# A change to a kernel

A Trainium2 kernel in raw Bass. Each change is traced through the code before it is run; then its result is given, and at the end why.

## The inputs

From the reference program:

~~~python
D_MODEL = 1024
BATCH = 1
SEQ = 512
DEPTH = 2
HEAD_DIM = 64
ROT_DIM = HEAD_DIM // 4
ROPE_THETA = 500000.0
NORM_EPS = 1e-6
Q_BLOCK = 128
D_FF = 2816
SB_HEADS = 4
NSA_HEADS = 8
NSA_GROUPS = 2
NSA_HPG = NSA_HEADS // NSA_GROUPS
NSA_CMP_LEN = 32
NSA_CMP_STRIDE = 16
NSA_CMP_HIDDEN = 2 * HEAD_DIM
NSA_SEL_LEN = 64
NSA_SEL_N = 16
NSA_WINDOW = 512
NSA_FORCED_SCORE = 1.0e4
DSA_HEADS = 4
DSA_IDX_HEADS = 8
DSA_IDX_DIM = 32
DSA_IDX_ROT = DSA_IDX_DIM // 4
DSA_TOPK = 256
SB_W = SB_HEADS * HEAD_DIM
NSA_QW = NSA_HEADS * HEAD_DIM
NSA_KVW = NSA_GROUPS * HEAD_DIM
DSA_QW = DSA_HEADS * HEAD_DIM
IN_WIDTHS = (SB_W, SB_W, SB_W,
             NSA_QW, NSA_KVW, NSA_KVW, NSA_KVW, NSA_KVW, NSA_KVW, NSA_KVW, 3 * NSA_HEADS,
             DSA_QW, HEAD_DIM, HEAD_DIM, DSA_IDX_HEADS * DSA_IDX_DIM, DSA_IDX_DIM, DSA_IDX_HEADS)
D_IN = sum(IN_WIDTHS)
DEPTH_2 = 1
HEADS_PER_GROUP = 8
DILATED_GROUPS = ((128, 1), (512, 4), (2048, 16))
N_GROUPS = len(DILATED_GROUPS)
def setup_inputs(seed=0):
    out = dict(first_inputs(seed))
    for name, value in second_inputs(seed + 1).items():
        if name != "x":
            out[name + "_2"] = value
    return out
def setup_inputs(seed=0):
    import zlib
    import numpy as np
    out = dict(_drawn_inputs(seed))
    spreads = {}
    factors = {'ffn1_norm': 2.922,
     'nsa_q_norm': 8.0,
     'nsa_k_norm': 8.0,
     'dsa_q_norm': 8.0,
     'dsa_k_norm': 8.0,
     'ffn2_norm': 4.012,
     'b_glu_2': 24.033,
     'b_conv_ln_2': 24.805,
     'rel_bias_table_2': 8.0,
     'g_pre_mix_2': 8.0,
     'b_dw_2': 31.689,
     'g_conv_ln_2': 8.0,
     'b_conv_out_2': 37.349,
     'g_post_mix_2': 8.0,
     'g_pre_ffn_2': 7.27,
     'g_post_ffn_2': 8.0}
    for name, (base, spread) in spreads.items():
        noise = np.random.default_rng([zlib.crc32(name.encode()), seed]).standard_normal(out[name].shape)
        drawn = base * np.exp(spread * noise) if base else spread * noise
        out[name] = jnp.asarray(drawn.astype(out[name].dtype))
    for name, factor in factors.items():
        out[name] = (out[name] * factor).astype(out[name].dtype)
    return out
~~~

## The kernel

This version passes the check below. Parts that the changes do not touch are left out, as marked.

~~~python
import math
import itertools
from contextlib import ExitStack
import numpy as np
import concourse.bass as bass
from concourse import mybir
P = 128
F32 = mybir.dt.float32
F32R = mybir.dt.float32r
ALU = mybir.AluOpType
ACT = mybir.ActivationFunctionType
AX = mybir.AxisListType
D, S, L = 1024, 512, 2
KD = D // P
# ... lines 15 to 20 left out
UNIT = 8 * P
SLOTS = 4
AHEAD = 3
GATE_UNITS, GATE_SLOTS = 16, 2
FFN_UNITS = 2 * FT + KD * 3
HD, G, SB_H = 64, 2, 4
STRIDE, NC = 16, 32
IDX_D = 32
# ... lines 29 to 31 left out
NG, NH2, CW = 3, 8, 31
CU = S + CW - 1
BW = 640
B2_WIDTHS = dict(b_value=KD, b_gate=KD, b_dw=KD, w_dw=KD * CW, g_ln=KD, b_ln=KD, b_conv_out=KD, g_post_mix=KD, g_post_ffn=KD)
B2 = {n: (sum(list(B2_WIDTHS.values())[:i]), w) for i, (n, w) in enumerate(B2_WIDTHS.items())}
B2_COLS = sum(B2_WIDTHS.values())
SBUF_END = 229344
class Place:
    def __init__(self, nc, start):
        self.nc, self.at, self.most = nc, start, start
    def tensor(self, name, cols, dtype=F32):
        t = self.nc.alloc_sbuf_tensor_at(name, [P, cols], dtype, offset=self.at)
        self.at += -(-cols * 4 // 32) * 32
        assert self.at <= 229368, (name, self.at)
        return t
def program(nc, A, out, layers=L, dumps=()):
    n_units = A["units"].shape[0]
    fixed = Place(nc, 16512)
# ... lines 50 to 52 left out
    h_hi = fixed.tensor("h_hi", KD * S, F32R)
    h_lo = fixed.tensor("h_lo", KD * S, F32R)
    raw = [fixed.tensor(f"unit_raw{s}", UNIT) for s in range(SLOTS)]
    w_hi, w_lo = [], []
    for i in range(SLOTS):
        if i == GATE_SLOTS:
            w_idle_at = fixed.at
        w_hi.append(fixed.tensor(f"unit_hi{i}", UNIT, F32R))
        w_lo.append(fixed.tensor(f"unit_lo{i}", UNIT, F32R))
    cst = fixed.tensor("constants", A["constants"].shape[1])
    gains = fixed.tensor("gains", A["gains"].shape[1])
# ... lines 64 to 69 stand in the diff
    ident, ones = cst[:, 0:P], cst[:, P:2 * P]
    inv_d_sq = cst[:, 2 * P:3 * P]
    inv_d = inv_d_sq[:, 0:1]
    arena = fixed.at
# ... lines 74 to 83 left out
    o_lo = part3.tensor("o_lo", KD * S, F32R)
    m_hi = part3.tensor("m_hi", KD * S, F32R)
    m_lo = part3.tensor("m_lo", KD * S, F32R)
# ... lines 87 to 119 left out
    cmp_t, gate_z = idle.tensor("cmp_t", 256), idle.tensor("gate_z", S)
# ... lines 121 to 146 left out
    b2 = nc.alloc_sbuf_tensor_at("block2_columns", [P, B2_COLS], F32, offset=SBUF_END - B2_COLS * 4)
# ... lines 148 to 152 left out
    u_conv = blk.tensor("u_conv", KD * CU)
    merge = Place(nc, blk.at)
    m_lo2 = merge.tensor("m_lo2", KD * S, F32R)
    ya = nc.alloc_sbuf_tensor_at("ya", [P, KD * S], F32, offset=merge.at)
    m_hi2 = merge.tensor("m_hi2", KD * S, F32R)
    c_hi_at = merge.at
# ... lines 159 to 165 stand in the diff
    o_hi2 = split_o.tensor("o_hi2", 4 * S, F32R)
    v2 = blk.tensor("v2", TB * NG * 512)
    qk = [blk.tensor(f"qk{i}", 6 * S) for i in range(2)]
# ... lines 169 to 173 left out
    y_mix = nc.alloc_sbuf_tensor_at("y_mix", [P, KD * S], F32, offset=c_hi_at)
    x_kept = nc.dram_tensor("x_kept", (P, KD * S), F32, kind="Internal").ap()
    gates_kept = nc.dram_tensor("gates_kept", (GATE_UNITS, P, S), F32, kind="Internal").ap()
    bias_once = nc.dram_tensor("bias_once", (NG * NH2, BW), F32, kind="Internal").ap()
    bias_dram = nc.dram_tensor("bias_rows", (NG * NH2, P * BW), F32, kind="Internal").ap()
    def bc(name, i):
        return b2[:, B2[name][0] + i:B2[name][0] + i + 1]
    def tile(t, k, n=S):
        return t[:, k * n:(k + 1) * n]
    bank = [nc.alloc_psum_tensor(f"bank{i}", [P, S], F32) for i in range(8)]
# ... lines 184 to 188 left out
    unit_hi, unit_lo, unit_used = sem("unit_hi_done"), sem("unit_lo_done"), sem("unit_used")
    arrived, released = sem("arrived"), sem("released")
    passed = sem("passed")
    gate_sent = sem("gate_sent")
    stored, x_final, x_final_pool = sem("stored"), sem("x_final"), sem("x_final_pool")
    bias_made, bias_stored = sem("bias_made"), sem("bias_stored")
    bias_in = [sem(f"bias_in{i}") for i in range(2)]
    s = {}
    for n in ("gains_in bias_tab_in bias_mm bias_out_a bias_out_v glu qk_out o_out conv job_parts mean centred c_norm c_val c_hi c_lo ya_out x_post y_norm "
              "sq_summed stat_sum stat_std stat_rs stat_diag rstd h_f32 h_hi h_lo "
              "dve_step x_val x_hi x_lo pad sb_out v_out t_out turned roped small_out hid cmp_mm cmp_keys cmp_turned mixer_in zn head_sum head_std gates vcb_zero x_sent x_back gate_z ab_scaled sig_in0 sig_in1 "
              "job_red job_sc job_exp job_tr job_pv pt_out ring_in ring_out o_part gate up sig_ab rs_out hid_n hid_tr split_hi split_lo coef cmp_scaled sb_z sb_sp sb_c sb_w sb_o sb_d sb_zm sb_abs sb_e sb_ln idx_acc "
              "cmp_exp cmp_sub merged_o o_hi o_lo o_tr sig branches part_sum m_val m_hi m_lo "
              "silu prod act_hi act_lo x_new sq zeroed ssq_add").split():
        s[n] = sem(n)
# ... lines 204 to 206 left out
    def fence(e, f):
        e.drain().then_inc(arrived, 1)
        if e is nc.gpsimd:
            e.wait_ge(arrived, 4 * f + 4)
            e.sem_inc(passed, 1)
# ... lines 212 to 214 left out
        e.sem_inc(passed, 1)
    def split_hi(act, r, u):
        act.wait_ge(raw_full[u % SLOTS], 16 * (r + u // SLOTS + 1))
        if not isinstance(r, int) or r * SLOTS + u >= SLOTS:
            act.wait_ge(unit_used, SLOTS * r + u - (SLOTS - 1) + 1)
        nc.scalar.activation(w_hi[u % SLOTS][:], raw[u % SLOTS][:], ACT.Copy).then_inc(unit_hi, 1)
    def split_lo(dve, r, u):
        dve.wait_ge(unit_hi, SLOTS * r + u + 1)
        nc.vector.tensor_tensor(w_lo[u % SLOTS][:], raw[u % SLOTS][:], w_hi[u % SLOTS][:].bitcast(F32),
                                ALU.subtract).then_inc(unit_lo, 1)
    def three(out_ap, w_h, w_l, r_h, r_l, first, last):
        nc.tensor.matmul(out_ap, w_h, r_h, start=first, stop=False)
        nc.tensor.matmul(out_ap, w_h, r_l, start=False, stop=False)
        return nc.tensor.matmul(out_ap, w_l, r_h, start=False, stop=last)
    def unit_product(pe, r, u, dst, hi, lo, k0=0, n=8, first=True, last=True, late=None, each=None):
        pe.wait_ge(unit_lo, SLOTS * r + u + 1)
        for k in range(n):
            w = slice(k * P, (k + 1) * P)
            if late is not None and k == n - 1:
                pe.wait_ge(late, n)
            if each is not None:
                pe.wait_ge(each, k + 1)
            mm = three(dst, w_hi[u % SLOTS][:, w], w_lo[u % SLOTS][:, w], tile(hi, k0 + k), tile(lo, k0 + k),
                       first and k == 0, last and k == n - 1)
        mm.then_inc(unit_used, 1)
    SPREAD_AT = 5
    def unit_part(pe, r, u, dst, first, end):
        if first == 0:
            pe.wait_ge(unit_lo, SLOTS * r + u + 1)
        for k in range(first, end):
            w = slice(k * P, (k + 1) * P)
            mm = three(dst[:], w_hi[u % SLOTS][:, w], w_lo[u % SLOTS][:, w], tile(h_hi, k), tile(h_lo, k), k == 0, k == KD - 1)
        if end == KD:
            mm.then_inc(unit_used, 1)
# ... lines 249 to 255 left out
    def sum_pe(pe):
        pe.wait_ge(consts_loaded, 16)
        for b in range(TB):
            mm = nc.tensor.matmul(bank[7][:, b:b + 1], ssq[:, b * P:(b + 1) * P], inv_d, start=True, stop=True)
        mm.then_inc(s["stat_sum"], 1)
# ... lines 261 to 275 left out
    def stats_dve(dve, use):
        dve.wait_ge(s["stat_std"], use + 1)
        nc.vector.reciprocal(tiny[:, 4:4 + TB], tiny[:, 0:TB]).then_inc(s["stat_rs"], 1)
        dve.wait_ge(s["stat_rs"], use + 1)
        for b in range(TB):
            nc.vector.tensor_scalar(diag[:, b * P:(b + 1) * P], ident, tiny[:, 4 + b:5 + b], None,
                                    ALU.mult).then_inc(s["stat_diag"], 1)
        dve.wait_ge(s["rstd"], use + 1)
    def scaled_hi(act, xk, hk, gain):
        nc.scalar.activation(hk, xk, ACT.Copy, scale=gain).then_inc(s["h_hi"], 1)
# ... lines 286 to 289 left out
    def ffn_pe(pe, f, r, post=False):
# ... lines 291 to 336 left out
    def ffn_act(act, f, r, g=None, last=False):
# ... lines 338 to 363 left out
    def ffn_dve(dve, f, r, g=None, last=False):
# ... lines 365 to 369 left out
        dve.sem_inc(s["x_new"], 2)
# ... lines 371 to 420 left out
            nc.gpsimd.tensor_tensor(ssq[:], ssq[:], sq[m % 2][:], ALU.add).then_inc(s["ssq_add"], 1)
# ... lines 422 to 424 left out
    def natural_unit(pe, r, u, banks, k0, nk, cols, first, last, read=None):
# ... lines 426 to 603 left out
    def mix1_dve(dve, f, r):
# ... lines 605 to 643 left out
        for u in range(32):
# ... lines 645 to 667 left out
            for c in range(3):
                for pair, at in enumerate((14, 15)):
# ... lines 670 to 675 left out
                    for b in blocks:
                        last = normalise(4 * c + b, zn[b], every, n, gn[:, c * 512:c * 512 + n * HD],
                                         cos16[:, b * 16:(b + 1) * 16], sin16[:, b * 16:(b + 1) * 16])
                        if c == 2:
                            link(last)
                            last = rope(zn[b][:, 128:512], every, 12, IDX_D, 4, cos8[:, b * 8:(b + 1) * 8], sin8[:, b * 8:(b + 1) * 8])
# ... lines 682 to 732 left out
        b, at = divmod(q, JOBS)
        uses = [("turn", *tile_of(q))] if tile_of(q) else []
# ... lines 735 to 757 left out
    gate_pieces, gate_end, at = {}, {0: -1}, 24 + GATE_FIRST
# ... lines 759 to 790 left out
    def mix2_pe(pe, f, r):
# ... lines 792 to 807 left out
        def turn(n, kb):
            pe.wait_ge(s["job_exp"], 4 * n + 4)
            dst = ring(("turn", n, kb))
            for c in range(4):
                mm = nc.tensor.transpose(dst[:, c * P:(c + 1) * P], prob[n % 2][:, c * S + kb * P:c * S + (kb + 1) * P], ident)
            mm.then_inc(s["ring_in"], 1)
# ... lines 814 to 840 left out
        def index(b, h):
            n, rows = (b + 1) * P, slice(32 * (h % 4), 32 * (h % 4) + 32)
            nc.tensor.matmul(ring(("index", b, h))[:, 0:n], heads_t[rows, (9 + h // 4) * S + b * P:(9 + h // 4) * S + (b + 1) * P],
                             heads_t[rows, 11 * S:11 * S + n], start=True, stop=True).then_inc(s["ring_in"], 1)
# ... lines 845 to 955 left out
            nc.scalar.activation(qk_hi_tile(t), tile(heads_t, t), ACT.Copy).then_inc(s["split_hi"], 1)
# ... lines 957 to 971 left out
                src = arrives(("turn", *tile_of(q)))
# ... lines 973 to 1099 left out
                dve.sem_inc(s["o_out"], 1)
# ... lines 1101 to 1122 left out
            nc.vector.tensor_tensor(tile(qk_lo, t), tile(heads_t, t), qk_hi_tile(t).bitcast(F32), ALU.subtract).then_inc(s["split_lo"], 1)
        dve.wait_ge(s["split_hi"], 10)
        nc.vector.tensor_tensor(kc_lo[:], kc_t[:], kc_hi[:].bitcast(F32), ALU.subtract).then_inc(s["split_lo"], 1)
# ... lines 1126 to 1181 left out
    def mix3_act(act, f, r, gn_col, l):
        def gates_in(m):
            if m == 0:
                act.wait_ge(gate_sent, 16 * GATE_UNITS * l + 16 * GATE_UNITS)
            act.dma_start(sig_ab[m % 2][:].rearrange("p (e t) -> p e t", e=2),
                          gates_kept[2 * m:2 * m + 2].rearrange("e p t -> p e t")).then_inc(s[f"sig_in{m % 2}"], 16)
# ... lines 1188 to 1208 left out
            nc.scalar.activation(tile(m_hi, m), val[0][:], ACT.Copy).then_inc(s["m_hi"], 1)
# ... lines 1210 to 1229 left out
        dve.sem_inc(s["x_new"], 2)
# ... lines 1231 to 1233 left out
            nc.vector.tensor_tensor(tile(o_lo, t), tile(o_t, t), tile(o_hi, t).bitcast(F32), ALU.subtract).then_inc(s["o_lo"], 1)
# ... lines 1235 to 1250 left out
            nc.vector.tensor_tensor(sig_c[m % 3][:], sig_c[m % 3][:], branch_bank(m, 2)[:], ALU.mult).then_inc(s["branches"], 1)
# ... lines 1252 to 1254 left out
            nc.vector.tensor_tensor(val[0][:], part[0][:], sig_c[m % 3][:], ALU.add).then_inc(s["m_val"], 1)
            dve.wait_ge(s["m_hi"], m + 1)
            nc.vector.tensor_tensor(tile(m_lo, m), val[0][:], tile(m_hi, m).bitcast(F32), ALU.subtract).then_inc(s["m_lo"], 1)
# ... lines 1258 to 1266 left out
                nc.vector.tensor_tensor(x[:, a], x[:, a], bank[3 + t % 2][:], ALU.add).then_inc(s["x_new"], 1)
# ... lines 1268 to 1272 left out
    def bias_rows_pe(pe):
        pe.wait_ge(s["bias_tab_in"], 32)
        for g in range(NG):
# ... lines 1276 to 1278 left out
            nc.tensor.matmul(bank[2 * g + 1][0:NH2, 0:P], lhs, hot[:, 512:BW], start=True, stop=True).then_inc(s["bias_mm"], 1)
    def bias_loads_act(act):
        act.dma_start(bias_tab[0:33, :], A["bias_table"]).then_inc(s["bias_tab_in"], 16)
        act.dma_start(one_hot[0:33, :], A["bias_one_hot"]).then_inc(s["bias_tab_in"], 16)
    def bias_rows_act(act):
        for g in range(NG):
            act.wait_ge(s["bias_mm"], g + 1)
            row = bias_row[0:NH2, g * BW:(g + 1) * BW]
            nc.scalar.activation(row[:, 0:512], bank[2 * g][0:NH2, :], ACT.Copy)
            nc.scalar.activation(row[:, 512:BW], bank[2 * g + 1][0:NH2, 0:P], ACT.Copy).then_inc(s["bias_out_a"], 1)
    def bias_rows_pool(pool):
        for g in range(NG):
            pool.wait_ge(s["bias_out_a"], g + 1)
            pool.dma_start(bias_once[g * NH2:(g + 1) * NH2], bias_row[0:NH2, g * BW:(g + 1) * BW]).then_inc(bias_made, 16)
    def bias_copies_pool(pool, l):
        n = NG * NH2 // L
        pool.wait_ge(bias_made, 16 * NG)
        rows = bias_once[bass.ds(n * l, n)].unsqueeze(1).to_broadcast([n, P, BW])
# ... lines 1297 to 1302 stand in the diff
    def job2(n):
        return n // 8, n // 4, n % 4
    def qk_tile(p, h, i):
        return slice(64 * (h % 2), 64 * (h % 2) + 64), qk[p % 2], i * S
    def blk1_pe(pe, f, r):
        pe.wait_ge(s["h_lo"], 2)
# ... lines 1309 to 1368 left out
        def slot(p, t):
            if 0 <= t - 2 < 8:
                pv(8 * p + t - 2)
            if t < 8:
                sc(8 * p + t)
            if 0 <= t - 1 < 8:
                tr(8 * p + t - 1)
        for p in range(PAIRS):
            for i in range(6):
                u = 28 + 6 * p + i
                pe.wait_ge(s["v_out"], 3 * TB)
                if 6 * p + i >= 2:
                    pe.wait_ge(s["qk_out"], 6 * p + i - 1)
                pe.wait_ge(unit_lo, SLOTS * r + u + 1)
                for k in range(KD):
                    w = slice(k * P, (k + 1) * P)
                    mm = three(bank[i % 2][:], w_hi[u % SLOTS][:, w], w_lo[u % SLOTS][:, w], tile(h_hi, k), tile(h_lo, k),
                               k == 0, k == KD - 1)
                    if k == 3 and p > 0:
                        slot(p - 1, 2 * i)
# ... lines 1389 to 1396 stand in the diff
        stats_act(act, 0, eps_col[:, 0:1])
        for u in range(12):
            split_hi(act, r, u + AHEAD)
            if u >= 8:
                act.wait_ge(unit_used, SLOTS * r + u + 1 + 1)
                for k in (2 * u - 16, 2 * u - 15):
                    act.wait_ge(s["h_f32"], k + 1)
                    nc.scalar.activation(tile(h_hi, k), val[k % 2][:], ACT.Copy).then_inc(s["h_hi"], 1)
            if u % 4 == 3:
                g = u // 4
                act.wait_ge(s["stat_rs"], 1)
                act.wait_ge(unit_used, SLOTS * r + u + 1 + 1)
# ... lines 1409 to 1412 left out
        for u in range(12, 28):
            c, j = divmod(u - 12, 2)
            split_hi(act, r, u + AHEAD)
            if j == 1:
                act.wait_ge(unit_used, SLOTS * r + u + 1 + 1)
# ... lines 1418 to 1420 left out
        def slot(p, t):
            if not 1 <= t <= 8:
                return
            n = 8 * p + t - 1
            b = n % 4
            (c0, c1, c2), width = spans(b)
            act.wait_ge(s["job_red"], n + 1)
            if n >= 1:
                act.wait_ge(s["job_tr"], n)
            nc.scalar.activation(prob2[:, 0:width], neg_s2[:, 0:width], ACT.Exp, scale=-1.0, bias=neg_m2[:, n:n + 1],
                                 accum_out=den2[:, n:n + 1]).then_inc(s["job_exp"], 1)
            act.wait_ge(s["job_tr"], n + 1)
            if n >= 1:
                act.wait_ge(s["job_pv"], n)
            for g, (at, w) in enumerate((c0, c1, c2)):
                a = nc.scalar.activation(prob_t2[:, at:at + w], bank[5 + g][:, 0:w], ACT.Copy)
            a.then_inc(s["pt_out"], 1)
        for p in range(PAIRS):
            for i in range(6):
                u = 28 + 6 * p + i
                split_hi(act, r, u + AHEAD)
                if p > 0:
                    slot(p - 1, 2 * i)
                act.wait_ge(unit_used, SLOTS * r + u + 1 + 1)
                if p >= 2 and i == 0:
                    act.wait_ge(s["job_pv"], 8 * (p - 1))
                nc.scalar.activation(qk[p % 2][:, i * S:(i + 1) * S], bank[i % 2][:], ACT.Copy,
# ... lines 1448 to 1455 stand in the diff
        nc.vector.tensor_copy(ssq[:], bank[6][:]).then_inc(s["rs_out"], 1)
        dve.wait_ge(s["rs_out"], 1)
        def normalised(k):
            if k >= 2:
                dve.wait_ge(s["h_lo"], k - 1)
            g = 3 * L * KD + k
            nc.vector.scalar_tensor_tensor(out=val[k % 2][:], in0=tile(x, k), scalar=gains[:, g:g + 1], in1=ssq[:],
                                           op0=ALU.mult, op1=ALU.mult).then_inc(s["h_f32"], 1)
        def normalised_lo(k):
            dve.wait_ge(s["h_hi"], k + 1)
            nc.vector.tensor_tensor(tile(h_lo, k), val[k % 2][:], tile(h_hi, k).bitcast(F32), ALU.subtract).then_inc(s["h_lo"], 1)
        taps = [(c, k) for c in range(KD) for k in range(CW)]
        at = [0]
        def convolve(count, tiles):
            while count > 0 and at[0] < len(taps) and taps[at[0]][0] < tiles:
                c, k = taps[at[0]]
                u0 = c * CU
                w = bc("w_dw", c * CW + k)
                if at[0] > 0:
                    dve.wait_ge(s["conv"], at[0])
                if k == 0:
                    dve.wait_ge(s["glu"], c + 1)
                    ins = nc.vector.tensor_scalar(val[0][:], u_conv[:, u0:u0 + S], w, bc("b_dw", c), ALU.mult, ALU.add)
                else:
                    dst = val[0][:] if k < CW - 1 else u_conv[:, u0 + CW - 1:u0 + CU]
                    ins = nc.vector.scalar_tensor_tensor(out=dst, in0=u_conv[:, u0 + k:u0 + k + S], scalar=w, in1=val[0][:],
                                                         op0=ALU.mult, op1=ALU.add)
                ins.then_inc(s["conv"], 1)
                at[0] += 1
                count -= 1
# ... lines 1486 to 1504 left out
        def slot(p, t):
            if 0 <= t - 2 < 8:
                n = 8 * p + t - 2
                _, h, b = job2(n)
                dve.wait_ge(s["job_pv"], n + 1)
                nc.vector.reciprocal(rden2[:, n:n + 1], den2[:, n:n + 1]).then_inc(s["dve_step"], 1)
                dve.wait_ge(s["dve_step"], n + 1)
                nc.vector.tensor_scalar(o2[:, b * 512 + h * HD:b * 512 + (h + 1) * HD], o_bank, rden2[:, n:n + 1], None,
                                        ALU.mult).then_inc(s["o_out"], 1)
            if t < 8:
                n = 8 * p + t
                _, h, b = job2(n)
                dve.wait_ge(s["job_sc"], n + 1)
                dve.wait_ge(bias_in[h % 2], 16 * 3 * (h // 2 + 1))
                if n >= 1:
                    dve.wait_ge(s["job_exp"], n)
                for g, (c0, w) in enumerate(spans(b)[0]):
                    off = (256, 768, 1280)[g]
                    ins = nc.vector.tensor_tensor_reduce(out=neg_s2[:, c0:c0 + w], in0=bank[2 + g][:, 0:w],
                                                         in1=bias_t[h % 2][:, off - w:off], scale=-1.0, scalar=3e38,
                                                         op0=ALU.add, op1=ALU.min, accum_out=neg_m3[:, g:g + 1])
                ins.then_inc(s["job_parts"], 1)
                dve.wait_ge(s["job_parts"], n + 1)
                nc.vector.tensor_reduce(neg_m2[:, n:n + 1], neg_m3[:, 0:3], AX.X, ALU.min).then_inc(s["job_red"], 1)
                dve.wait_ge(s["job_red"], n + 1)
        for p in range(PAIRS):
            for i in range(6):
                u = 28 + 6 * p + i
                split_lo(dve, r, u + AHEAD)
                for half in range(2):
# ... lines 1535 to 1543 stand in the diff
        pool.wait_ge(bias_stored, 16 * L)
        for h in range(NH2):
            if h >= 2:
                pool.wait_ge(s["job_red"], 4 * (h - 1))
            for g in range(NG):
                src = bias_dram[g * NH2 + h][P - 1:P - 1 + P * (BW - 1)].rearrange("(a w) -> a w", w=BW - 1)
# ... lines 1550 to 1636 stand in the diff
            if m >= 2:
                act.wait_ge(s["sq_summed"], m - 1)
            nc.scalar.activation(sq[m % 2][:], tile(y_mix, m), ACT.Square).then_inc(s["sq"], 1)
        stats_act(act, 1, eps_col[:, 0:1], bank[5])
        for k in range(KD):
            act.wait_ge(s["x_post"], k + 1)
            g = (3 * L + 1) * KD + k
            scaled_hi(act, tile(x, k), tile(h_hi, k), gains[:, g:g + 1])
            if k >= 2:
                act.wait_ge(s["sq_summed"], KD - 1 + k - 1)
# ... lines 1647 to 1654 stand in the diff
            nc.vector.tensor_tensor(tile(o_lo2, t), bank[t % 2][:], tile(o_hi2, t).bitcast(F32), ALU.subtract).then_inc(s["o_lo"], 1)
        dve.wait_ge(s["mean"], 1)
# ... lines 1657 to 1665 stand in the diff
                    dve.wait_ge(s["c_lo"], k - 1)
                nc.vector.scalar_tensor_tensor(out=val[k % 2][:], in0=u_conv[:, k * CU + CW - 1:(k + 1) * CU],
                                               scalar=bc("g_ln", k), in1=bank[6][:], op0=ALU.mult, op1=ALU.mult).then_inc(s["c_norm"], 1)
            if k >= 1:
# ... lines 1670 to 1696 stand in the diff
                if k >= 2:
                    dve.wait_ge(s["x_post"], k - 1)
                nc.vector.scalar_tensor_tensor(out=val[k % 2][:], in0=tile(y_mix, k), scalar=bc("g_post_mix", k), in1=bank[6][:],
                                               op0=ALU.mult, op1=ALU.mult).then_inc(s["y_norm"], 1)
# ... lines 1701 to 1703 left out
    def blk2_pool(pool, f):
        fence(pool, f)
        nc.gpsimd.memset(ssq[:], 0.0).then_inc(s["ssq_add"], 2)
        sum_squares(pool)
        for k in range(KD):
            pool.wait_ge(s["y_norm"], k + 1)
            nc.gpsimd.tensor_tensor(tile(x, k), tile(x, k), val[k % 2][:], ALU.add).then_inc(s["x_post"], 1)
# ... lines 1711 to 1725 left out
    PER_LAYER, PHASES = 52, 5
    R2, F2 = L * PER_LAYER, L * PHASES
    with nc.Block() as block:
        @block.sync
        def _(sp):
# ... lines 1731 to 1738 left out
            with sp.Fori(1, n_units // SLOTS) as r:
                for q in range(SLOTS):
                    sp.wait_ge(unit_lo, SLOTS * r + q - (SLOTS - 1))
# ... lines 1742 to 1750 left out
        def _(pe):
            pe.sem_inc(unit_used, 1)
            bias_rows_pe(pe)
            with pe.Fori(0, L) as l:
                r, f = l * PER_LAYER, l * PHASES
                ffn_pe(pe, f, r)
                mix1_pe(pe, f + 1, r + 17)
                mix2_pe(pe, f + 2, r + 25)
# ... lines 1759 to 1766 stand in the diff
            bias_rows_act(act)
            act.wait_ge(gains_loaded, 16)
            for m in range(KD):
                act.wait_ge(loaded[m // 2], 16)
                scaled_hi(act, tile(x, m), tile(h_hi, m), gains[:, m:m + 1])
                if m >= 3:
                    act.wait_ge(s["ssq_add"], m - 2)
                nc.scalar.activation(sq[m % 2][:] if m else ssq[:], tile(x, m), ACT.Square).then_inc(s["sq"], 1)
# ... lines 1775 to 1778 left out
            with act.Fori(0, L) as l:
                r, f = l * PER_LAYER, l * PHASES
                ffn_act(act, f, r, 3 * KD * l + KD)
                mix1_act(act, f + 1, r + 17, l)
                mix2_act(act, f + 2, r + 25, l)
# ... lines 1784 to 1791 stand in the diff
            nc.vector.memset(eps_col[:, 1:2], LN_EPS)
            dve.wait_ge(gains_loaded, 16)
            for m in range(KD):
                dve.wait_ge(loaded[m // 2], 16)
                scaled_lo(dve, tile(x, m), tile(h_hi, m), tile(h_lo, m), gains[:, m:m + 1], m + 1)
                if m == 1:
                    split_lo(dve, 0, 0)
                if m >= 1:
                    dve.wait_ge(s["sq"], m + 1)
                    if m >= 2:
                        dve.wait_ge(s["ssq_add"], m - 1)
                    nc.vector.tensor_tensor(ssq[:], ssq[:], sq[m % 2][:], ALU.add).then_inc(s["ssq_add"], 1)
# ... lines 1804 to 1806 left out
            with dve.Fori(0, L) as l:
                r, f = l * PER_LAYER, l * PHASES
                ffn_dve(dve, f, r, 3 * KD * l + KD)
                mix1_dve(dve, f + 1, r + 17)
                mix2_dve(dve, f + 2, r + 25)
# ... lines 1812 to 1819 stand in the diff
            with pool.Fori(0, L) as l:
                f = l * PHASES
                ffn_pool(pool, f)
# ... lines 1823 to 1833 left out
def whole_units(w):
    return column_tiles(w).reshape(-1, P, UNIT)
def gate_up_units(w):
    return w.reshape(KD, P, 2, FT, P).transpose(3, 2, 1, 0, 4).reshape(2 * FT, P, UNIT)
def down_units(w):
    tiles = column_tiles(w)
# ... lines 1840 to 1843 left out
def natural_units(w):
    q = w.shape[1] // 512
    return w.reshape(4, 2, P, q, 512).transpose(3, 0, 2, 1, 4).reshape(4 * q, P, UNIT)
# ... lines 1847 to 1852 left out
def mixer_units(a, l):
    w, parts, at = a["w_in"][l], {}, 0
# ... lines 1855 to 1867 left out
    branches = whole_units(np.concatenate([a["w_br_a"][l], heads_b, a["w_br_c"][l]], 0))
    merge = [gates[2, :2]]
# ... lines 1870 to 1874 left out
def block2_units(a):
    w = a["w_in_2"][0]
    aw = NG * NH2 * HD
    q, k, v = w[:, :aw], w[:, aw:2 * aw], w[:, 2 * aw:3 * aw]
    glu, ga, gc = w[:, 3 * aw:3 * aw + 2 * D], w[:, 3 * aw + 2 * D:3 * aw + 3 * D], w[:, 3 * aw + 3 * D:]
    glu = whole_units(glu).reshape(2, KD, P, UNIT).transpose(1, 0, 2, 3).reshape(2 * KD, P, UNIT)
# ... lines 1881 to 1888 stand in the diff
    w2 = a["nsa_cmp_w2"][l].transpose(1, 0, 2).reshape(P, 2 * HD)
    pos = a["nsa_cmp_pe"][l].reshape(2, 2, STRIDE, HD).transpose(3, 0, 1, 2).reshape(HD, 4 * STRIDE)
    return np.concatenate([np.broadcast_to(row, (P, len(row))), w2, np.concatenate([pos, pos])], 1)
def rope_table(pos, rot):
    inv = (np.float32(500000.0) ** (-np.arange(0, rot, 2, dtype=np.float32) / np.float32(rot))).astype(np.float32)
# ... lines 1894 to 1953 left out
~~~

## The check

Each version is built for the chip and then run in the instruction-level simulator with its race detector on. The run must end, and the outputs must be finite and agree with the reference within bounds. A version can fail by a data race, a semaphore race, a deadlock, NaN or inf, wrong values, a read of memory that it has not written, or a refusal by the build. The simulator fills memory that was never written with NaN and refuses most reads of bytes that still belong to an earlier tile.

## Change 1, to the kernel above

~~~diff
--- before.py
+++ after.py
@@ -64,6 +64,7 @@
     tiny = fixed.tensor("norm_small", 8)
     eps_col = fixed.tensor("eps_col", 2)
     val = [fixed.tensor(f"val{i}", S) for i in range(2)]
+    sq_at = fixed.at
     sq = [fixed.tensor(f"sq{i}", S) for i in range(2)]
     ssq = fixed.tensor("ssq", S)
     diag = val[0]
@@ -159,7 +160,8 @@
     c_hi = merge.tensor("c_hi", KD * S, F32R)
     c_lo = merge.tensor("c_lo", KD * S, F32R)
     o_lo2 = nc.alloc_sbuf_tensor_at("o_lo2", [P, 4 * S], F32R, offset=merge.at)
-    sig2 = [merge.tensor(f"sig2_{i}", S) for i in range(2)]
+    sig2 = [merge.tensor(f"sig2_{i}", 2 * S) for i in range(3)]
+    sig2.append(nc.alloc_sbuf_tensor_at("sig2_3", [P, 2 * S], F32, offset=sq_at))
     part2_ = [merge.tensor(f"part2_{i}", S) for i in range(2)]
     o2 = blk.tensor("o2", TB * NH2 * HD)
     split_o = Place(nc, blk.at)
@@ -1297,6 +1299,12 @@
         pool.dma_start(bias_dram[bass.ds(n * l, n)].rearrange("h (a w) -> h a w", w=BW), rows).then_inc(bias_stored, 16)
     PAIRS = NH2 // 2
     VB = ([0, 1, 2, 3], [4, 5, 6, 7], [0, 1, 2, 3])
+    GATES2, TAIL_FIRST = 8, 28 + 6 * PAIRS
+    BLK1_GROUPS, BLK2_GROUPS = 15, 7
+    TAIL_SLOTS = 10
+    SENT_BASE = 16 * GATE_UNITS * L
+    def tail_slots(e, k):
+        return [t for t in range(TAIL_SLOTS) if (2 * t + 1) * KD * GATES2 // (2 * TAIL_SLOTS) == KD * e + k]
     def spans(b):
         n0, n = min(b + 1, 2) * P, (b + 1) * P
         return ((0, n0), (n0, n), (n0 + n, n)), n0 + 2 * n
@@ -1389,8 +1397,21 @@
                 mm.then_inc(unit_used, 1)
                 if p > 0:
                     slot(p - 1, 2 * i + 1)
-        for t in range(10):
-            slot(PAIRS - 1, t)
+        for e in range(GATES2):
+            u = TAIL_FIRST + e
+            if e < 2:
+                pe.wait_ge(s["qk_out"], 6 * PAIRS - 1 + e)
+            else:
+                pe.wait_ge(s["gate_z"], e - 1)
+            pe.wait_ge(unit_lo, SLOTS * r + u + 1)
+            for k in range(KD):
+                w = slice(k * P, (k + 1) * P)
+                mm = three(bank[e % 2][:], w_hi[u % SLOTS][:, w], w_lo[u % SLOTS][:, w], tile(h_hi, k), tile(h_lo, k),
+                           k == 0, k == KD - 1)
+                if k == KD - 1:
+                    mm.then_inc(unit_used, 1)
+                for t in tail_slots(e, k):
+                    slot(PAIRS - 1, t)
     def blk1_act(act, f, r):
         fence(act, f)
         act.dma_start(b2[:], A["block2_columns"]).then_inc(s["mixer_in"], 16)
@@ -1448,8 +1469,17 @@
                                      scale=QS if i % 2 == 0 else 1.0).then_inc(s["qk_out"], 1)
                 if p > 0:
                     slot(p - 1, 2 * i + 1)
-        for t in range(10):
-            slot(PAIRS - 1, t)
+        act.wait_ge(s["glu"], KD)
+        for e in range(GATES2):
+            u = TAIL_FIRST + e
+            split_hi(act, r, u + AHEAD)
+            for k in range(KD):
+                for t in tail_slots(e, k):
+                    slot(PAIRS - 1, t)
+            act.wait_ge(unit_used, SLOTS * r + u + 1 + 1)
+            if e >= 2:
+                act.wait_ge(gate_sent, SENT_BASE + 16 * (e - 1))
+            nc.scalar.activation(sq[e % 2][:], bank[e % 2][:], ACT.Copy).then_inc(s["gate_z"], 1)
     def blk1_dve(dve, f, r):
         fence(dve, f)
         stats_dve(dve, 0)
@@ -1535,9 +1565,12 @@
                     if p > 0:
                         slot(p - 1, 2 * i + half)
                     convolve(3, KD)
-        for t in range(10):
-            slot(PAIRS - 1, t)
-            convolve(3, KD)
+        for e in range(GATES2):
+            split_lo(dve, r, TAIL_FIRST + e + AHEAD)
+            for k in range(KD):
+                for t in tail_slots(e, k):
+                    slot(PAIRS - 1, t)
+                    convolve(3, KD)
         convolve(1000, KD)
     def blk1_pool(pool, f):
         fence(pool, f)
@@ -1550,87 +1583,156 @@
                 lo = 256 if g == 0 else 0
                 off = (0, 256, 768)[g]
                 pool.dma_start(bias_t[h % 2][:, off:off + 512 - lo], src[:, lo:512]).then_inc(bias_in[h % 2], 16)
+        for e in range(GATES2):
+            pool.wait_ge(s["gate_z"], e + 1)
+            if e >= 1:
+                pool.wait_ge(gate_sent, SENT_BASE + 16 * e)
+            pool.dma_start(gates_kept[e], sq[e % 2][:]).then_inc(gate_sent, 16)
+    CONV_UNIT = (8, 9, 12, 15, 16, 17, 18, 19)
+    GATES_AT = {2: (10, 11), 3: (13, 14)}
+    GATE_BANKS = ((2, 3), (4, 0), (2, 3), (4, 0))
+    MIX_FIRST = 20
+    def conv_bank(m):
+        return bank[(1, 5)[m % 2]]
+    def sig_count(m):
+        return 2 * m + 2 if m < 4 else 8 + m - 3
+    def sig_of(m):
+        return sig2[m % 2 if m not in (4, 5) else m - 2]
     def blk2_pe(pe, f, r):
+        unit_product(pe, r, 0, bank[2][:], h_hi, h_lo)
         fence(pe, f)
-        for k in range(KD):
-            mm = nc.tensor.matmul(bank[5][:], inv_d_sq, u_conv[:, k * CU + CW - 1:(k + 1) * CU], start=(k == 0), stop=(k == KD - 1))
-        mm.then_inc(s["mean"], 1)
-        for t in range(4):
+        def turn(t):
             if t >= 2:
                 pe.wait_ge(s["o_lo"], t - 1)
             for b in range(TB):
                 mm = nc.tensor.transpose(bank[t % 2][:, b * P:(b + 1) * P], o2[:, b * 512 + t * P:b * 512 + (t + 1) * P], ident)
             mm.then_inc(s["o_tr"], 1)
-        pe.wait_ge(s["o_lo"], 4)
-        for u in range(4):
+        def attention_out(u, no, banks, free):
             pe.wait_ge(unit_lo, SLOTS * r + u + 1)
             for i in range(2):
-                if 2 * u + i >= 2:
-                    pe.wait_ge(s["ya_out"], 2 * u + i - 1)
+                if free[i]:
+                    pe.wait_ge(s["ya_out"], free[i])
                 for k in range(4):
+                    if no == 0 and i == 0:
+                        pe.wait_ge(s["o_lo"], max(k, 1) + 1)
                     w = slice((4 * i + k) * P, (4 * i + k + 1) * P)
-                    mm = three(bank[i][:], w_hi[u][:, w], w_lo[u][:, w], tile(o_hi2, k), tile(o_lo2, k), k == 0, k == 3)
+                    mm = three(bank[banks[i]][:], w_hi[u % SLOTS][:, w], w_lo[u % SLOTS][:, w], tile(o_hi2, k), tile(o_lo2, k), k == 0, k == 3)
             mm.then_inc(unit_used, 1)
-            if u == 2:
-                pe.wait_ge(s["ssq_add"], 2 + KD)
-                sum_pe(pe)
+        turn(0)
+        turn(1)
+        for k in range(KD):
+            mm = nc.tensor.matmul(bank[5][:], inv_d_sq, u_conv[:, k * CU + CW - 1:(k + 1) * CU], start=(k == 0), stop=(k == KD - 1))
+        mm.then_inc(s["mean"], 1)
+        turn(2)
+        turn(3)
+        attention_out(1, 0, (3, 4), (0, 0))
+        attention_out(2, 1, (0, 1), (0, 0))
+        pe.wait_ge(s["ssq_add"], 2 + KD)
+        sum_pe(pe)
+        pe.wait_ge(s["ya_out"], 2)
+        unit_part(pe, r, 3, bank[3], 0, SPREAD_AT)
         spread_pe(pe, 0)
-        pe.wait_ge(s["ya_out"], KD)
-        with pe.Fori(0, 2) as i:
-            for t in range(4):
-                pe.wait_ge(s["m_val"], 4 * i + t + 1)
-                for j in range(3):
-                    hi, lo = (c_hi, c_lo) if j == 2 else (h_hi, h_lo)
-                    if j == 2:
-                        pe.wait_ge(s["c_lo"], KD)
-                    unit_product(pe, r + 1 + 3 * i, 3 * t + j, bank[3 * (t % 2) + j][:], hi, lo)
+        unit_part(pe, r, 3, bank[3], SPREAD_AT, KD)
+        attention_out(4, 2, (4, 0), (2, 3))
+        attention_out(5, 3, (1, 5), (4, 4))
+        pe.wait_ge(s["ya_out"], 5)
+        unit_product(pe, r, 6, bank[4][:], h_hi, h_lo)
+        pe.wait_ge(s["ya_out"], 6)
+        unit_product(pe, r, 7, bank[0][:], h_hi, h_lo)
+        for m in range(KD):
+            for j, u in enumerate(GATES_AT.get(m, ())):
+                pe.wait_ge(s["sig"], 2 * m - 4 + j + 1)
+                unit_product(pe, r, u, bank[GATE_BANKS[m][j]][:], h_hi, h_lo)
+            if m < 2:
+                pe.wait_ge(s["ya_out"], 7 + m)
+            else:
+                pe.wait_ge(s["branches"], m - 1)
+            unit_product(pe, r, CONV_UNIT[m], conv_bank(m)[:], c_hi, c_lo, each=s["c_lo"] if m == 0 else None)
         pe.wait_ge(s["m_lo"], KD - 1)
         for m in range(KD):
             pe.wait_ge(s["x_new"], m + 1)
-            unit_product(pe, r + 7 + m // 4, m % 4, bank[6 + m % 2][:], m_hi2, m_lo2, late=s["m_lo"])
+            unit_product(pe, r, MIX_FIRST + m, bank[6 + m % 2][:], m_hi2, m_lo2, late=s["m_lo"])
             if m >= 1:
                 tile_sum_pe(pe, m - 1, KD + m, bank[5], s["sq_summed"])
         tile_sum_pe(pe, KD - 1, 2 * KD, bank[5], s["stat_sum"])
         spread_pe(pe, 1)
     def blk2_act(act, f, r):
+        def gates_in(m):
+            act.dma_start(sig_of(m)[:].rearrange("p (e t) -> p e t", e=2),
+                          gates_kept[2 * m - 8:2 * m - 6].rearrange("e p t -> p e t")).then_inc(s[f"sig_in{m % 2}"], 16)
         fence(act, f)
         for t in range(4):
             act.wait_ge(s["o_tr"], t + 1)
             nc.scalar.activation(tile(o_hi2, t), bank[t % 2][:], ACT.Copy).then_inc(s["o_hi"], 1)
+        act.wait_ge(gate_sent, SENT_BASE + 16 * GATES2)
         def square(k):
             act.wait_ge(s["centred"], k + 1)
             act.wait_ge(s["ssq_add"], k + 1)
             nc.scalar.activation(sq[k % 2][:], u_conv[:, k * CU + CW - 1:(k + 1) * CU], ACT.Square).then_inc(s["sq"], 1)
-        def attention_out(u):
+        def attention_out(u, no, banks):
             act.wait_ge(unit_used, SLOTS * r + u + 1 + 1)
             for i in range(2):
-                nc.scalar.activation(tile(ya, 2 * u + i), bank[i][:], ACT.Copy).then_inc(s["ya_out"], 1)
-        split_hi(act, r, AHEAD)
-        for u, tiles in enumerate(((0, 1, 2), (3, 4, 5), (6, 7))):
-            for k in tiles:
-                square(k)
-            attention_out(u)
-            split_hi(act, r, u + 1 + AHEAD)
+                nc.scalar.activation(tile(ya, 2 * no + i), bank[banks[i]][:], ACT.Copy).then_inc(s["ya_out"], 1)
+        def sigmoids(m):
+            if m < 4:
+                act.wait_ge(unit_used, SLOTS * r + (GATES_AT[m][1] if m in GATES_AT else 7) + 1 + 1)
+                if m >= 2:
+                    act.wait_ge(s["branches"], m - 1)
+                for j in range(2):
+                    nc.scalar.activation(sig_of(m)[:, j * S:(j + 1) * S], bank[GATE_BANKS[m][j]][:], ACT.Sigmoid).then_inc(s["sig"], 1)
+            else:
+                act.wait_ge(s[f"sig_in{m % 2}"], 16 * (m // 2 - 1))
+                nc.scalar.activation(sig_of(m)[:], sig_of(m)[:], ACT.Sigmoid).then_inc(s["sig"], 1)
+        split_hi(act, r, 3)
+        for k in range(KD):
+            square(k)
+            if k == 4:
+                attention_out(1, 0, (3, 4))
+                split_hi(act, r, 4)
+        gates_in(4)
+        attention_out(2, 1, (0, 1))
+        split_hi(act, r, 5)
         stats_act(act, 0, eps_col[:, 1:2])
+        gates_in(5)
+        split_hi(act, r, 6)
         for k in range(KD):
             act.wait_ge(s["c_norm"], k + 1)
             nc.scalar.activation(val[k % 2][:], val[k % 2][:], ACT.Silu, bias=bc("b_ln", k)).then_inc(s["c_val"], 1)
             act.wait_ge(s["c_val"], k + 1)
             nc.scalar.activation(tile(c_hi, k), val[k % 2][:], ACT.Copy).then_inc(s["c_hi"], 1)
-            if k == 0:
-                attention_out(3)
-        with act.Fori(0, 2) as i:
-            for t in range(4):
-                for j in range(3):
-                    split_hi(act, r + 1 + 3 * i, 3 * t + j + AHEAD)
-                    if j < 2:
-                        act.wait_ge(unit_used, SLOTS * (r + 1 + 3 * i) + 3 * t + j + 1 + 1)
-                        act.wait_ge(s["branches"], 4 * i + t + 1)
-                        nc.scalar.activation(sig2[j][:], bank[3 * (t % 2) + j][:], ACT.Sigmoid).then_inc(s["sig"], 1)
-                act.wait_ge(s["m_val"], 4 * i + t + 3)
-                nc.scalar.activation(m_hi2[:, bass.ds(4 * i * S + t * S, S)], val[t % 2][:], ACT.Copy).then_inc(s["m_hi"], 1)
+            if k == 1:
+                split_hi(act, r, 7)
+            if k == 4:
+                attention_out(4, 2, (4, 0))
+                split_hi(act, r, 8)
+            if k == 7:
+                attention_out(5, 3, (1, 5))
+                split_hi(act, r, 9)
+                split_hi(act, r, 10)
+        act.wait_ge(unit_used, SLOTS * r + 3 + 1 + 1)
+        sigmoids(0)
+        sigmoids(1)
+        for u in range(8, MIX_FIRST):
+            split_hi(act, r, u + AHEAD)
+            m = CONV_UNIT.index(u) if u in CONV_UNIT else None
+            if m in GATES_AT:
+                sigmoids(m)
+            if u == 10:
+                sigmoids(4)
+                sigmoids(5)
+            if u == 13:
+                gates_in(6)
+            if u == 14:
+                sigmoids(6)
+            if u == 16:
+                gates_in(7)
+            if u == 17:
+                sigmoids(7)
+            if m is not None:
+                act.wait_ge(s["m_val"], m + 1)
+                nc.scalar.activation(tile(m_hi2, m), val[m % 2][:], ACT.Copy).then_inc(s["m_hi"], 1)
         for m in range(KD):
-            split_hi(act, r + 7 + m // 4, m % 4 + AHEAD)
+            split_hi(act, r, MIX_FIRST + m + AHEAD)
             act.wait_ge(s["x_new"], m + 3)
             if m == 0:
                 act.wait_ge(s["ssq_add"], KD + 2)
@@ -1647,8 +1749,6 @@
             nc.scalar.activation(sq[k % 2][:], tile(x, k), ACT.Square).then_inc(s["sq"], 1)
     def blk2_dve(dve, f, r):
         fence(dve, f)
-        dve.sem_inc(s["m_val"], 2)
-        dve.sem_inc(s["branches"], 1)
         dve.sem_inc(s["x_new"], 2)
         for t in range(4):
             dve.wait_ge(s["o_hi"], t + 1)
@@ -1657,9 +1757,10 @@
         for k in range(KD):
             uk = u_conv[:, k * CU + CW - 1:(k + 1) * CU]
             nc.vector.tensor_tensor(uk, uk, bank[5][:], ALU.subtract).then_inc(s["centred"], 1)
-        for u in range(AHEAD):
-            split_lo(dve, r, u + AHEAD)
-        stats_dve(dve, 0)
+        for u in range(3, 7):
+            split_lo(dve, r, u)
+            if u == 5:
+                stats_dve(dve, 0)
         for k in range(KD + 1):
             if k < KD:
                 if k >= 2:
@@ -1670,27 +1771,28 @@
                 dve.wait_ge(s["c_hi"], k)
                 nc.vector.tensor_tensor(tile(c_lo, k - 1), val[(k - 1) % 2][:], tile(c_hi, k - 1).bitcast(F32),
                                         ALU.subtract).then_inc(s["c_lo"], 1)
-            if k == 0:
-                split_lo(dve, r, 2 * AHEAD)
-        with dve.Fori(0, 2) as i:
-            for t in range(4):
-                for j in range(3):
-                    split_lo(dve, r + 1 + 3 * i, 3 * t + j + AHEAD)
-                dve.wait_ge(unit_used, SLOTS * (r + 1 + 3 * i) + 3 * t + 3 + 1)
-                dve.wait_ge(s["sig"], 8 * i + 2 * t + 2)
-                a = bass.ds(4 * i * S + t * S, S)
-                nc.vector.tensor_tensor(part2_[0][:], sig2[0][:], ya[:, a], ALU.mult)
-                nc.vector.scalar_tensor_tensor(out=part2_[1][:], in0=bank[3 * (t % 2) + 2][:], scalar=b2[:, bass.ds(B2["b_conv_out"][0] + 4 * i + t, 1)],
-                                               in1=sig2[1][:], op0=ALU.add, op1=ALU.mult).then_inc(s["branches"], 1)
-                dve.wait_ge(s["branches"], 4 * i + t + 2)
-                nc.vector.tensor_tensor(val[t % 2][:], part2_[0][:], part2_[1][:], ALU.add).then_inc(s["m_val"], 1)
-                dve.wait_ge(s["m_hi"], 4 * i + t + 1)
-                nc.vector.tensor_tensor(m_lo2[:, a], val[t % 2][:], m_hi2[:, a].bitcast(F32), ALU.subtract).then_inc(s["m_lo"], 1)
-        with dve.Fori(0, 2) as i:
-            for t in range(4):
-                split_lo(dve, r + 7 + i, t + AHEAD)
-                dve.wait_ge(unit_used, SLOTS * (r + 7 + i) + t + 1 + 1)
-                nc.vector.tensor_copy(y_mix[:, bass.ds(4 * i * S + t * S, S)], bank[6 + t % 2][:]).then_inc(s["x_new"], 1)
+            if k in (3, 6):
+                split_lo(dve, r, 7 + k // 6)
+        split_lo(dve, r, 9)
+        split_lo(dve, r, 10)
+        for u in range(8, MIX_FIRST):
+            split_lo(dve, r, u + AHEAD)
+            if u not in CONV_UNIT:
+                continue
+            m = CONV_UNIT.index(u)
+            dve.wait_ge(unit_used, SLOTS * r + u + 1 + 1)
+            dve.wait_ge(s["sig"], sig_count(m))
+            nc.vector.tensor_tensor(part2_[0][:], sig_of(m)[:, 0:S], tile(ya, m), ALU.mult)
+            nc.vector.scalar_tensor_tensor(out=part2_[1][:], in0=conv_bank(m)[:], scalar=bc("b_conv_out", m),
+                                           in1=sig_of(m)[:, S:2 * S], op0=ALU.add, op1=ALU.mult).then_inc(s["branches"], 1)
+            dve.wait_ge(s["branches"], m + 1)
+            nc.vector.tensor_tensor(val[m % 2][:], part2_[0][:], part2_[1][:], ALU.add).then_inc(s["m_val"], 1)
+            dve.wait_ge(s["m_hi"], m + 1)
+            nc.vector.tensor_tensor(tile(m_lo2, m), val[m % 2][:], tile(m_hi2, m).bitcast(F32), ALU.subtract).then_inc(s["m_lo"], 1)
+        for m in range(KD):
+            split_lo(dve, r, MIX_FIRST + m + AHEAD)
+            dve.wait_ge(unit_used, SLOTS * r + MIX_FIRST + m + 1 + 1)
+            nc.vector.tensor_copy(tile(y_mix, m), bank[6 + m % 2][:]).then_inc(s["x_new"], 1)
         stats_dve(dve, 1)
         for k in range(KD + 1):
             if k < KD:
@@ -1759,8 +1861,8 @@
                 mix3_pe(pe, f + 3, r + 29)
                 ffn_pe(pe, f + 4, r + 35)
             blk1_pe(pe, F2, R2)
-            blk2_pe(pe, F2 + 1, R2 + 13)
-            ffn_pe(pe, F2 + 2, R2 + 22, post=True)
+            blk2_pe(pe, F2 + 1, R2 + BLK1_GROUPS)
+            ffn_pe(pe, F2 + 2, R2 + BLK1_GROUPS + BLK2_GROUPS, post=True)
         @block.scalar
         def _(act):
             bias_loads_act(act)
@@ -1784,8 +1886,8 @@
                 mix3_act(act, f + 3, r + 29, 3 * KD * l + 2 * KD, l)
                 ffn_act(act, f + 4, r + 35, 3 * KD * l + 3 * KD)
             blk1_act(act, F2, R2)
-            blk2_act(act, F2 + 1, R2 + 13)
-            ffn_act(act, F2 + 2, R2 + 22, last=True)
+            blk2_act(act, F2 + 1, R2 + BLK1_GROUPS)
+            ffn_act(act, F2 + 2, R2 + BLK1_GROUPS + BLK2_GROUPS, last=True)
         @block.vector
         def _(dve):
             nc.vector.memset(eps_col[:, 0:1], EPS)
@@ -1812,8 +1914,8 @@
                 mix3_dve(dve, f + 3, r + 29, 3 * KD * l + 2 * KD)
                 ffn_dve(dve, f + 4, r + 35, 3 * KD * l + 3 * KD)
             blk1_dve(dve, F2, R2)
-            blk2_dve(dve, F2 + 1, R2 + 13)
-            ffn_dve(dve, F2 + 2, R2 + 22, last=True)
+            blk2_dve(dve, F2 + 1, R2 + BLK1_GROUPS)
+            ffn_dve(dve, F2 + 2, R2 + BLK1_GROUPS + BLK2_GROUPS, last=True)
         @block.gpsimd
         def _(pool):
             bias_rows_pool(pool)
@@ -1881,8 +1983,11 @@
     qk = np.stack([whole_units(q).reshape(NG, NH2 // 2, P, UNIT), whole_units(k).reshape(NG, NH2 // 2, P, UNIT)], 1)
     qk = qk.transpose(2, 0, 1, 3, 4).reshape(-1, P, UNIT)
     ao = column_tiles(a["w_attn_out_2"][0]).reshape(4, 2, P, 4, P).transpose(0, 2, 1, 3, 4).reshape(4, P, UNIT)
-    merge = np.stack([whole_units(ga), whole_units(gc), whole_units(a["w_conv_out_2"][0])], 1).reshape(-1, P, UNIT)
-    return [natural_units(v), glu, qk, ao, merge, whole_units(a["w_mix_out_2"][0])]
+    ga, gc, conv = whole_units(ga), whole_units(gc), whole_units(a["w_conv_out_2"][0])
+    tail = np.stack([ga[4:], gc[4:]], 1).reshape(-1, P, UNIT)
+    merge = np.stack([ga[0], ao[0], ao[1], gc[0], ao[2], ao[3], ga[1], gc[1], conv[0], conv[1], ga[2], gc[2], conv[2], ga[3], gc[3],
+                      *conv[3:]])
+    return [natural_units(v), glu, qk, tail, merge, whole_units(a["w_mix_out_2"][0])]
 def mixer_gains(a, l):
     q, k, dq, dk = a["nsa_q_norm"][l], a["nsa_k_norm"][l], a["dsa_q_norm"][l], a["dsa_k_norm"][l]
     row = np.concatenate([q] * 8 + [k[1]] * 2 + [k[2]] * 2 + [dq] * 4 + [dk] * 2 + [k[0]] * 2)
~~~

### Trace

1. Hunks in order.
- `sq_at`: names the start of `sq[0]`, `sq[1]`.
- `sig2`: three tensors of `2 * S` after `c_lo`, plus `sig2_3` on `sq`.
- Constants and `tail_slots`: units 52 to 59 of block one; 15 and 7 groups.
- `blk1_pe/act/dve/pool`: eight gate products on banks 0 and 1, copied to `sq`, sent to `gates_kept`; semaphores `gate_z`, `gate_sent`.
- `CONV_UNIT`, `GATES_AT`, `GATE_BANKS`, `sig_count`, `sig_of`: block two tables.
- `blk2_pe/act/dve`: reordered units, loops unrolled, `sem_inc` biases on `m_val` and `branches` removed.
- Main: group offsets. Host: unit order `tail`, `merge`.

2. Unit order. Block one has 28 + 24 + 8 = 60 units, 15 groups; block two 20 + 8 = 28, 7 groups; 22 groups as before. `merge` puts conv 0..7 at indices 8, 9, 12, 15, 16, 17, 18, 19, equal to `CONV_UNIT`; ga2, gc2 at 10, 11; ga3, gc3 at 13, 14. Splits: tail makes 55..62, block two 3..10, then 11..22, then 23..30, on both engines. No unit is skipped.

3. Do all engines run all ten tail slots? `(2 * t + 1) * 64 // 20` gives 3, 9, 16, 22, 28, 35, 41, 48, 54, 60, each inside 0..63, so each slot runs once, the last at e=7, k=4.

4. Can the tail hang? PE at e=0, 1 waits `qk_out` 23 and 24, which are the last copies of banks 0 and 1; from e=2 it waits `gate_z` e-1, the copy of the same bank. Act at e waits unit e-1 through `split_hi` and then runs slots at the same point as PE. Pool reaches its gate loop after h=7 waits `job_red` 24, which pairs 0..2 supply before the tail. No cycle appears.

5. `sq` in the tail: act waits `gate_sent` BASE + 16(e-1), that is DMA e-2 complete. Pool keeps one DMA in flight with `SENT_BASE + 16 * e`, so partial counts of two DMAs cannot mix, the hazard the Trainium skill names for a shared DMA semaphore. Block two's squares follow `SENT_BASE + 16 * GATES2`. Closed.

6. The early `unit_product(pe, r, 0, bank[2]...)` stands before the fence. Score reads of bank 2 are ordered: PE's last `pv` needs act's exponential, which waits `job_red`. The bank of `o_bank` is in an omitted line; whether its last read shares bank 2 is not decided here.

7. Layout after `u_conv`, in units of S: `m_lo2` 0-8, `m_hi2`/`ya` 8-16, `c_hi` 16-24, `c_lo` 24-32, `o_lo2` and `sig2[0..1]` 32-36, `sig2[2]` 36-38, `part2_` 38-40. `gates_in(4)` writes 36-38, clear of `o_lo2`. `gates_in(5)` writes `sq` after `stats_act`; PE's sum waits `ssq_add` 2 + KD, so pool has read every square. The wait inside `stats_act` is omitted. The complete space total cannot be formed from the printed lines.

8. Banks in block two. Unit 1 uses 3, 4; unit 2 uses 0, 1 after `o_lo` 4; unit 3 takes bank 3 after `ya_out` 2; unit 4 takes 4 and 0 after 2 and 3; unit 5 takes 1 and 5 after 4; units 6 and 7 wait `ya_out` 5 and 6; conv 0 and 1 wait 7 and 8; later conv waits `branches` m-1. Each matches the last reader. Bank 5's mean read precedes the squares that PE waited for.

9. Gate banks: units 10 and 11 wait `sig` 1 and 2, which are m=0's reads of banks 2 and 3; units 13 and 14 wait 3 and 4, which are m=1's reads of banks 4 and 0. These hold as long as 0 and 1 are the first sigmoids, which they are.

10. Does `sig_count` match the order in which act raises `sig`? Run act: `sigmoids(0)` gives 2, `sigmoids(1)` gives 4. In the loop, u=10 has m None, so only `sigmoids(4)` and `sigmoids(5)` run, one increment each: 5, 6. At u=12, `sigmoids(2)` raises 7, 8. At u=14 `sigmoids(6)` raises 9. At u=15 `sigmoids(3)` raises 10, 11. At u=17 `sigmoids(7)` raises 12.

11. DVE waits `2 * m + 2` for m below 4. For m=0 and 1 that is 2 and 4, correct. For m=2 it waits 6, which `sigmoids(5)` already meets; it needs 8. For m=3 it waits 8, and it needs 11. The late ones are safe: m=4..7 wait 9, 10, 11, 12 and need only 5, 6, 9, 12.

12. Could another wait order m=2? At u=12 DVE does `split_lo(15)`, which needs act's `split_hi(15)`; act issues that before `sigmoids(2)`. It then waits `unit_used` for unit 12. PE's unit 12 waits `branches` 1 and its weights, nothing after `sigmoids(2)`. So DVE's `sig_of(2)[:, 0:S]` read and act's write of `sig2[0]` have no ordering edge. The engines are independent processors joined only by semaphores, as the Trainium skill states in its architecture overview.

13. For m=3: DVE's `split_lo(18)` needs `split_hi(18)`, again before `sigmoids(3)` in act's u=15 pass; unit 15 on PE waits `branches` 2. The same gap lies on `sig2[1]`. On likely timing act finishes its two sigmoids while PE runs unit 12's 24 matmuls, so values may come out right, but nothing enforces it.

14. Is that a semaphore race instead? `sig` is raised by act alone, in queue order, so each count is reached by one fixed increment; the wait is merely too low. It is a memory race.

15. Remaining waits. `gates_in(6)` at u=13 follows `m_val` 3, `gates_in(7)` at u=16 follows `m_val` 4; `sig_in` waits are 16 and 32, one DMA in flight per semaphore at each. `val[m % 2]` is rewritten after `m_hi` of m-2. The removed biases match the changed counts `m + 1`. Act's `split_hi(10)` needs unit 6, which needs `ya_out` 5, already raised by unit 4's copies. No hang found.

16. Weighing: the m=2 read of `sig2[0]` is unordered on every schedule, and m=3 repeats it later. The `o_bank` question is open and would be of the same kind. The forecast is a data race reported between act's sigmoid write and DVE's `part2_` multiply.

Verdict before the run: it fails with a data race (chance of passing: 6 in 100).

### Result

The version failed with a data race.

~~~text
RaceCondition: Single-core race (core 0)
READ(sig2_0_154) without proper synchronization with prior op WRITE(sig2_0_154) which is Activation instruction #1720, but this READ is only synchronized with Activation instructions through #1719.
Prior Instruction I-11387 : ACT Activation wait:S[branches]>=1 out=[dt.float32@sig2_0_154_set:[[1024, 128], [1, 512]]] in=[dt.float32@bank2_set:[[512, 128], [1, 512]], 0, 1, 0] func=ActivationFunctionType.Sigmoid  update:S[sig]++1
Current Instruction I-15112 : DVE TensorTensor wait:S[sig]>=6 out=[dt.float32@part2_0_158_set:[[512, 128], [1, 512]]] in=[dt.float32@sig2_0_154_set:[[1024, 128], [1, 512]], dt.float32@ya_149_set+1024:[[4096, 128], [1, 512]]] op=AluOpType.mult 
~~~

## Trying a fix

Steps 10 to 13 found it. The DVE read with `S[sig]>=6` is m=2's `sig2_0` multiply; Activation #1720, reading `bank2`, is `sigmoids(2)`'s first half, raise 7. `sig_count` must give the actual raises: 8 for m=2, 11 for m=3, and likewise for m=4..7.

~~~diff
--- before.py
+++ after.py
@@ -1596,5 +1596,5 @@
         return bank[(1, 5)[m % 2]]
     def sig_count(m):
-        return 2 * m + 2 if m < 4 else 8 + m - 3
+        return (2, 4, 8, 11, 5, 6, 9, 12)[m]
     def sig_of(m):
         return sig2[m % 2 if m not in (4, 5) else m - 2]
~~~

Count 8 covers both halves of `sigmoids(2)`, and 11 both of `sigmoids(3)`, so both reads become ordered. Counts 5, 6, 9 and 12 name the single raises of m=4 to 7. No cycle appears: act reaches each raise before it waits for that m's `m_val`. No buffer moves. The risk is a later fault in the merge tail or the final feed-forward that the stopped run never reached, with some lines left out. Chance of passing: 88 in 100.

The patched version passed the check.

The passing run confirms the order on both gate reads that had too low a count and shows no later fault in the simulator; the patched version was not run on a chip. The patch cures the fault and adds no needless order: once m=3 has waited for 11, counts 5, 6 and 9 are already met. The cure needed new counts only for m=2 and m=3: as step 11 found, the old counts 9, 10, 11 and 12 for m=4 to 7 were already high enough, so those did not have to give the exact raises. It gives up no part of the change. No further printed place needs the same repair.

## Why change 1 failed

The rule is from the Trainium skill's architecture overview: engines run in parallel and synchronise only through semaphores. Before the change act raised `sig` twice per tile in tile order, and DVE waited `8 * i + 2 * t + 2`, so each count was reached only by that tile's own second sigmoid.

A chip could read m=0's old gate from `sig2[0]` in the failing version; no run shows how often.

The trace in hindsight. The forecast before the run was right, and steps 10 to 12 decided it. The gap of step 13 was not reached by the failing run; the patched version closes it by waiting for 11. Step 6 left the `o_bank` question open and rested on the unprinted `pv`; step 7 rested on the unprinted wait in `stats_act`. The patched version keeps those accesses, and the simulator accepts them. Step 13's remark on likely timing is a guess that no run tested.

To carry over. When a change alters the order or the number of the increments that one engine's compute instructions make to a counting semaphore that this engine alone raises, list them in that engine's issue order with the value that each leaves, and check that each consumer's count is at least the value after its own producer's last increment, whatever the producer's index, and that the engine reaches that count before it waits for the consumer.
